# A change to a kernel

A Trainium2 kernel in Tile. Each change is traced through the code before it is run; then its result is given, and at the end why.

## The inputs

From the reference program:

~~~python
D_MODEL = 1024
BATCH = 1
SEQ = 256
DEPTH = 2
PLE_DIM = 256
HEAD_DIM = 64
DIFF_HEADS = 4
DSA_HEADS = 8
IDX_HEADS = 8
IDX_DIM = 64
TOPK_MAX = 256
N_GROUPS = 4
EXPERTS_PER_GROUP = 8
TOP_K_IN_GROUP = 2
D_EXPERT = 256
ROPE_THETA = 500000.0
ROT_DIM = HEAD_DIM // 4
Q_BLOCK = 128
LN_EPS = 1e-5
NEG_INF = -1e30
ALPHA = (2 * DEPTH) ** 0.25
BETA = (8 * DEPTH) ** -0.25
DIFF_WIDTH = DIFF_HEADS * 2 * HEAD_DIM
DSA_WIDTH = DSA_HEADS * HEAD_DIM
SPLIT_SIZES = (DIFF_WIDTH, DIFF_WIDTH, DIFF_WIDTH, DSA_WIDTH, DSA_WIDTH, DSA_WIDTH,
               IDX_HEADS * IDX_DIM, IDX_DIM, IDX_HEADS, D_MODEL, D_MODEL)
W_IN_COLS = sum(SPLIT_SIZES)
kernel_name = 'hybrid_diffattn_dsa_hiermoe_deepnorm'
_drawn_inputs = setup_inputs
def setup_inputs(seed: int = 0) -> dict:
    key = jax.random.key(seed)
    ks = jax.random.split(key, 24)
    L, D = DEPTH, D_MODEL
    G, E, F = N_GROUPS, EXPERTS_PER_GROUP, D_EXPERT
    nrm = lambda k, shape, scale: jax.random.normal(k, shape, jnp.float32) * scale
    return {
        'x': nrm(ks[0], (BATCH, SEQ, D), 1.0),
        'p': nrm(ks[1], (L, BATCH, SEQ, PLE_DIM), 1.0),
        'positions': jnp.broadcast_to(jnp.arange(SEQ, dtype=jnp.int32), (BATCH, SEQ)),
        'w_in': nrm(ks[2], (L, D, W_IN_COLS), D ** -0.5),
        'diff_lambda': nrm(ks[3], (L, 4, HEAD_DIM), 0.1),
        'diff_subln_g': 1.0 + nrm(ks[4], (L, 2 * HEAD_DIM), 0.01),
        'w_branch_diff': nrm(ks[5], (L, DIFF_WIDTH, D), DIFF_WIDTH ** -0.5),
        'w_branch_dsa': nrm(ks[6], (L, DSA_WIDTH, D), DSA_WIDTH ** -0.5),
        'w_out': nrm(ks[7], (L, D, D), BETA * D ** -0.5),
        'ln1_g': 1.0 + nrm(ks[8], (L, D), 0.01),
        'ln1_b': nrm(ks[9], (L, D), 0.01),
        'w_route_group': nrm(ks[10], (L, D, G), D ** -0.5),
        'b_route_group': nrm(ks[11], (L, G), 0.01),
        'w_route_expert': nrm(ks[12], (L, D, G * E), D ** -0.5),
        'b_route_expert': nrm(ks[13], (L, G * E), 0.01),
        'w_exp_gate': nrm(ks[14], (L, G, E, D, F), D ** -0.5),
        'w_exp_up': nrm(ks[15], (L, G, E, D, F), D ** -0.5),
        'w_exp_down': nrm(ks[16], (L, G, E, F, D), BETA * F ** -0.5),
        'w_ple': nrm(ks[17], (L, PLE_DIM, D), BETA * PLE_DIM ** -0.5),
        'w_ple_gate': nrm(ks[18], (L, D, D), D ** -0.5),
        'ln2_g': 1.0 + nrm(ks[19], (L, D), 0.01),
        'ln2_b': nrm(ks[20], (L, D), 0.01),
    }
def setup_inputs(seed=0):
    import zlib
    import numpy as np
    out = dict(_drawn_inputs(seed))
    spreads = {}
    factors = {'diff_lambda': 3.643,
     'diff_subln_g': 8.0,
     'ln1_g': 3.157,
     'ln1_b': 2.774,
     'b_route_group': 5.384,
     'b_route_expert': 6.103,
     'ln2_g': 3.479,
     'ln2_b': 3.238}
    for name, (base, spread) in spreads.items():
        noise = np.random.default_rng([zlib.crc32(name.encode()), seed]).standard_normal(out[name].shape)
        drawn = base * np.exp(spread * noise) if base else spread * noise
        out[name] = __import__('jax').numpy.asarray(drawn.astype(out[name].dtype))
    for name, factor in factors.items():
        out[name] = (out[name] * factor).astype(out[name].dtype)
    return out
~~~

## The kernel

This version passes the check below. Parts that the changes do not touch are left out, as marked.

~~~python
import math
from contextlib import ExitStack
import numpy as np
import concourse.bass as bass
import concourse.tile as tile
from concourse import mybir
from concourse.bass import ds
from concourse._compat import with_exitstack
F32 = mybir.dt.float32
F32R = mybir.dt.float32r
BF16 = mybir.dt.bfloat16
F16 = mybir.dt.float16
I32 = mybir.dt.int32
AF = mybir.ActivationFunctionType
OP = mybir.AluOpType
AX = mybir.AxisListType
PSUM = bass.MemoryType.PSUM
D = 1024
S = 256
DEPTH = 2
P = 128
KT = D // P
TT = S // P
HD = 64
ROT = 16
HALF = 8
THETA = 500000.0
TOPK = 64
NG, EPG = 4, 8
NE = NG * EPG
FE = 256
PLE = 256
EPS = 1e-5
NEG = -1e30
GONE = -3e38
TAKEN = -3.2e38
ALPHA = (2 * DEPTH) ** 0.25
FAR = 1000.0
NFIX = 6
NBIG = 12
SEC = ["iq", "sq", "sk", "sv", "dq", "dk", "dv", "ga0", "ga1", "gb0", "gb1"]
N_IN = 4 * len(SEC)
O_BR = N_IN
O_OUT = O_BR + 8
O_PLE = O_OUT + 8
O_PLG = O_PLE + 2
O_EXP = O_PLG + 8
N_SLOT = O_EXP + 6 * NE
class Arena:
    def __init__(self, n):
        self.n, self.clock, self.low = n, 0, n
        self.free_at = {b: b - n for b in range(n)}
    def take(self, load, young):
        assert self.free_at, "the arena is full"
        order = sorted(self.free_at, key=self.free_at.get)
        b = order[0] if load else order[max(0, len(order) - 1 - young)]
        del self.free_at[b]
        self.low = min(self.low, len(self.free_at))
        return b
    def give(self, b):
        self.clock += 1
        assert b not in self.free_at
        self.free_at[b] = self.clock
@with_exitstack
def tile_hybrid_trunk(ctx: ExitStack, tc: tile.TileContext, x_in, xT_in, pT_in, pos_in, ws, wik, wrt, lnv,
                      brt, lamv, sublnv, out, places=47, t2b=4, young=4, gsb=1, hTb=1, silb=2, nring=5, early=(4, 5, 6), nahead=4, apart=8, npre=36, wA=1, wB=1, wC=1, wD=1, wE=3, inorder=2, e0=2, e1=2,  nearly_=0, peng_=1, ifat=3, im=0, df=0, dh=15, nol=0, diag=1, rpool='0000', lastemb=1, lastat=6, pre_if=(4,5), npair=6, fh=False, fg=0, order=(0,1,2,6,3,7,4,8,5,9,10), engs=None, nemb=1, nwarm=9, nfine=2, nah=4, o1=False, o2=False, o3=True, o4=True, order2=True, pa=2, pb=7, f1=True):
    nc = tc.nc
    V, A, G = nc.vector, nc.scalar, nc.gpsimd
    class Tensor:
        last = None
        def matmul(self, *a, **k):
            self.last = nc.tensor.matmul(*a, **k)
        def transpose(self, *a, **k):
            self.last = nc.tensor.transpose(*a, **k)
    PE = Tensor()
    def behind(*instructions):
        c = ExitStack()
        for i in instructions:
            if i is not None:
                c.enter_context(tc.issue_after(i.ins))
        return c
    def in_turn():
        return tc.issue_after(PE.last.ins)
    cp = ctx.enter_context(tc.tile_pool(name="cp", bufs=1))
    wk = ctx.enter_context(tc.tile_pool(name="wk", bufs=2))
    ps = ctx.enter_context(tc.tile_pool(name="ps", bufs=4, space=PSUM))
    cnt = [0]
    def nm(s):
        cnt[0] += 1
        return f"{s}_{cnt[0]}"
    def acc():
        return ps.tile([P, 512], F32, tag="acc", bufs=4, name=nm("acc"))
    def bank():
        return ps.tile([P, 512], F32, tag="mm", bufs=4, name=nm("mm"))
    def wt(shape, dt, tag, bufs):
        return wk.tile(shape, dt, tag=tag, bufs=bufs, name=nm(tag))
    arena = Arena(places)
    class Held:
        def __init__(self, shape, dt=F32, load=False, place=None):
            self.b = arena.take(load, young) if place is None else place
            self.t = wk.tile([P, 1024], dt, tag=f"a{self.b}", bufs=1, name=nm("a"))
            if len(shape) == 2:
                names = "a b"
                self.v = self.t[:, :shape[0] * shape[1]].rearrange("p (a b) -> p a b", a=shape[0])
            else:
                self.v = self.t[:, :shape[0]]
        def free(self):
            arena.give(self.b)
    class Gathered:
        def __init__(self, held=True):
            self.h = Held([KT, P]) if held else None
            self.half = [self.h.v[:, 4 * i:4 * i + 4, :] if held else t2([P, 4, P]) for i in range(2)]
        def free(self):
            if self.h:
                self.h.free()
    def free(*hs):
        for h in hs:
            h.free()
    def load(l, i, shape):
        r = Held(shape, load=True)
        nc.sync.dma_start(r.t, ws[l, i])
        return r
    class Split:
        def __init__(self, nb):
            self.hi = [Held([4, S], F32R) for _ in range(nb // 4)]
            self.lo = [Held([4, S], F32R) for _ in range(nb // 4)]
        def get(self, k, t):
            ts = slice(t * P, (t + 1) * P)
            return self.hi[k // 4].v[:, k % 4, ts], self.lo[k // 4].v[:, k % 4, ts]
        def put(self, q, t, src):
            ts = slice(t * P, (t + 1) * P)
            split(self.hi[q].v[:, :, ts], self.lo[q].v[:, :, ts], src)
        def free(self):
            free(*self.hi, *self.lo)
    def t2(shape, dt=F32):
        return wt(shape, dt, "t2", t2b)
    def cuts(shape):
        t, at = t2(shape), [0]
        def cut(*shape, rows=P):
            n = math.prod(shape)
            c = t[:rows, at[0]:at[0] + n]
            at[0] += n
            assert at[0] <= 512
            names = "abc"[:len(shape)]
            return c.rearrange(f"p ({' '.join(names)}) -> p {' '.join(names)}", **dict(zip(names, shape)))
        return cut
    def bcast_load(src, offset, n, t):
        nc.sync.dma_start(t, bass.AP(tensor=src.tensor, offset=src.offset + offset, ap=[[0, P], [1, n]]))
    copied = [None, None]
    def split(hi, lo, src, eng=V):
        copied[0] = A.activation(hi, src, AF.Copy)
        copied[1] = eng.tensor_tensor(lo, src, hi, op=OP.subtract)
# ... lines 153 to 175 left out
    identr = cp.tile([P, P], F32R, name="identr")
    ident = identr.bitcast(F32)
    identb = cp.tile([P, P], BF16, name="identb")
    trib = cp.tile([P, P], BF16, name="trib")
    onesb = cp.tile([P, P], BF16, name="onesb")
    cmb = cp.tile([P, S], BF16, name="cmb")
    iom = cp.tile([P, P], F16, name="iom")
    kbon = cp.tile([P, NE], F32, name="kbon")
    few = cp.tile([P, 8], F32, name="few")
    kid, mhalf, nlams = few[:, 0:2], few[:, 2:6], few[:, 6:6 + DEPTH]
    cs = cp.tile([P, TT, HALF], F32, name="cs")
    sn = cp.tile([P, TT, HALF], F32, name="sn")
    def causal(t):
        return cmb[:, P * (TT - 1 - t):]
    def constants():
# ... lines 191 to 201 left out
        V.tensor_scalar(cmb, jpf, float(P), NEG, op0=OP.is_gt, op1=OP.mult)
# ... lines 203 to 222 left out
        V.tensor_scalar(kk, kk, magic, None, op0=OP.add)
# ... lines 224 to 229 left out
        PIF = 3.14159250259
# ... lines 231 to 234 left out
        V.tensor_tensor(ang, ang, kk, op=OP.max)
# ... lines 236 to 238 left out
    def factors(lv):
        cut = cuts([P, 512])
        lp, le = cut(DEPTH, 2, HD), cut(DEPTH, 2)
        lvv = lv.v.rearrange("p (l a b d) -> p l a b d", l=DEPTH, a=2, b=2)
        for l in range(DEPTH):
            V.tensor_tensor(lp[:, l], lvv[:, l, :, 0, :], lvv[:, l, :, 1, :], op=OP.mult)
        lv.free()
        V.tensor_reduce(le, lp, axis=AX.X, op=OP.add)
        A.activation(le, le, AF.Exp)
        V.tensor_tensor(nlams, le[:, :, 1], le[:, :, 0], op=OP.subtract)
        for l in range(DEPTH):
            V.tensor_scalar(nlams[:, l:l + 1], nlams[:, l:l + 1], -(0.8 - 0.6 * math.exp(-0.3 * l)), None, op0=OP.add)
    def mm3(o, xs, wh, wl, start, stop):
        PE.matmul(o, xs[0], wh, start=start, stop=False)
        PE.matmul(o, xs[0], wl, start=False, stop=False)
        PE.matmul(o, xs[1], wh, start=False, stop=stop)
    def parts(w, ring=None, eng=V, old=False):
        if ring:
            ring.append(ring.pop(0))
        r = Held([2, 512], F32R, load=old, place=ring[-1] if ring else None)
        split(r.v[:, 0, :], r.v[:, 1, :], w, eng)
        return r
    def proj(l, first, nk, xs, apart=0, ahead=(), ready=()):
        o = [acc() for _ in range(TT)]
        late = []
        def mm(t, kt, w):
            mm3(o[t], xs.get(kt, t), w.v[:, 0, :], w.v[:, 1, :], kt == 0, kt == nk - 1)
        for s in range(nk // 2):
# ... lines 267 to 282 left out
        for kt, w in late:
            mm(1, kt, w)
            w.free()
        return o
    def small_T(o, xs, kt, wh, wl):
        hi, lo = xs.hi[kt // 4].v[:, kt % 4, :], xs.lo[kt // 4].v[:, kt % 4, :]
        PE.matmul(o, wh, hi, start=kt == 0, stop=False)
        PE.matmul(o, wl, hi, start=False, stop=False)
        PE.matmul(o, wh, lo, start=False, stop=kt == KT - 1)
    def transpose4(src, xs, q, t):
        b = bank()
        for j in range(4):
            PE.transpose(b[:, j * P:(j + 1) * P], src[:, j * P:(j + 1) * P], ident)
        xs.put(q, t, b.rearrange("p (j q) -> p j q", j=4))
    def wide(i, l):
        r = Held([D])
        nc.sync.dma_start(r.v[0:1], lnv[l, i:i + 1])
        G.partition_broadcast(r.v, r.v[0:1])
        return r
    def halves(x):
        return [[x[t].v[:, h * 512:(h + 1) * 512] for h in range(2)] for t in range(TT)]
    class Norm:
        def __init__(self, z, y, g, b, done, resid=None):
            self.z, self.y, self.g, self.b, self.done, self.resid = z, y, g, b, done, resid
            self.st = wt([P, TT, 2, 6], F32, "st", 1)
            self.mv = wt([P, TT, 2], F32, "mv", 1)
            self.rs = wt([P, TT, 1], F32, "rs", 1)
        def stats(self, t):
            for h in range(2):
                if self.resid:
                    self.resid(t, h)
                V.bn_stats(self.st[:, t, h, :], self.z[t][h])
            V.bn_aggr(self.mv[:, t, :], self.st[:, t])
            V.tensor_scalar(self.rs[:, t], self.mv[:, t, 1:2], EPS, None, op0=OP.add)
            return G.tensor_tensor(self.rs[:, t], self.rs[:, t], mhalf[:, :1], op=OP.pow)
        def apply(self, t, ordered=False):
            i = None
            for h in range(2):
                c = slice(h * 512, (h + 1) * 512)
                y = self.y[t].v[:, c]
                with behind(i if ordered else None):
                    V.scalar_tensor_tensor(y, self.z[t][h], self.mv[:, t, 0:1], self.g[:, c], op0=OP.subtract, op1=OP.mult)
                i = V.scalar_tensor_tensor(y, y, self.rs[:, t], self.b[:, c], op0=OP.mult, op1=OP.add)
                self.done(t, h)
            return i
    def rope(q, nh, E):
        cb = cs[:, :, None, :].to_broadcast([P, TT, nh, HALF])
        sb = sn[:, :, None, :].to_broadcast([P, TT, nh, HALF])
        qa, qb = q[:, :, :, 0:HALF], q[:, :, :, HALF:ROT]
        r = t2([P, 4, TT, 8, HALF])
        E.tensor_tensor(r[:, 0, :, :nh], qa, cb, op=OP.mult)
        E.tensor_tensor(r[:, 1, :, :nh], qb, sb, op=OP.mult)
        E.tensor_tensor(r[:, 2, :, :nh], qb, cb, op=OP.mult)
        E.tensor_tensor(r[:, 3, :, :nh], qa, sb, op=OP.mult)
        E.tensor_tensor(qa, r[:, 0, :, :nh], r[:, 1, :, :nh], op=OP.subtract)
        E.tensor_tensor(qb, r[:, 2, :, :nh], r[:, 3, :, :nh], op=OP.add)
    def heads_T(o, scale, late=False):
        q, qT = Held([TT, 512]), Held([4, S])
        for t in range(TT):
            A.activation(q.v[:, t, :], o[t], AF.Copy)
        rope(q.v.rearrange("p t (h d) -> p t h d", d=HD), 8, V)
        def turned_():
            for t in range(TT):
                b = bank()
                for j in range(4):
                    PE.transpose(b[:, j * P:(j + 1) * P], q.v[:, t, j * P:(j + 1) * P], ident)
                A.activation(qT.v[:, :, t * P:(t + 1) * P], b.rearrange("p (j q) -> p j q", j=4), AF.Copy, scale=scale)
            q.free()
# ... lines 351 to 356 left out
    for l in range(DEPTH):
# ... lines 358 to 364 left out
        def index_key():
# ... lines 366 to 370 left out
            b = bank()
            for kt in range(KT):
                small_T(b[:72, :S], xT, kt, ikh.v[:, kt, :], ikl.v[:, kt, :])
            free(ikh, ikl)
            kw = t2([P, S])
            A.activation(kw[:72], b[:72, :S], AF.Copy)
            b = bank()
            for t in range(TT):
                PE.transpose(b[:, t * 72:(t + 1) * 72], kw[:72, t * P:(t + 1) * P], ident[:72, :72])
            ik = t2([P, TT, 2, HD])
            bv = b[:, :TT * 72].rearrange("p (t n) -> p t n", t=TT)
            A.activation(ik[:, :, 0, :], bv[:, :, :HD], AF.Copy)
            V.tensor_scalar(iw, bv[:, :, HD:], float(8 ** -0.5), None, op0=OP.mult)
            rope(ik[:, :, 0:1, :], 1, V)
            V.tensor_copy(ik[:, :, 1, :], ik[:, :, 0, :])
            b = bank()
            for t in range(TT):
                PE.transpose(b[:, t * P:(t + 1) * P], ik[:, t].rearrange("p a d -> p (a d)"), ident)
            A.activation(ikT, b[:, :S], AF.Copy)
        smask = wt([P, TT, S], BF16, "sil", silb)
        iw = wt([P, TT, 8], F32, "iw", 1)
        ikT = wt([P, S], F32, "hT", hTb)
        def index_mask(iq, t):
            nk = P * (t + 1)
            sc = t2([P, S])
            per = 512 // nk
            ts = slice(t * P, (t + 1) * P)
            first = True
            for h0 in range(0, 8, 2 * per):
                bb = [bank(), bank()]
                for i in range(per):
                    for s in range(2):
                        PE.matmul(bb[s][:, i * nk:(i + 1) * nk], iq.v[s * 64:(s + 1) * 64, h0 // 2 + i, ts],
                                  ikT[s * 64:(s + 1) * 64, :nk], start=True, stop=True)
                for s in range(2):
                    r = t2([P, 512])
                    A.activation(r, bb[s], AF.Relu, scale=float(HD ** -0.5))
                    for i in range(per):
                        h = h0 + 2 * i + s
                        V.scalar_tensor_tensor(sc[:, :nk], r[:, i * nk:(i + 1) * nk], iw[:, t, h:h + 1],
                                               causal(t) if first else sc[:, :nk], op0=OP.mult, op1=OP.add)
                        first = False
            m8 = wt([P, 8], F32, "m8", 2)
            for r in range(TOPK // 8):
# ... lines 415 to 418 left out
        def scores(qT, kT, t, j0, per, mask):
            nk = P * (t + 1)
            ts = slice(t * P, (t + 1) * P)
            bb = [bank(), bank()]
            n = mask.shape[-1]
            if n == nk:
                mk = mask[:, None, :].to_broadcast([P, per, nk])
                for s in range(2):
                    PE.matmul(bb[s].rearrange("p (a k) -> p a k", k=nk), identb, mk, start=True, stop=False)
            for i in range(per):
                for s in range(2):
                    PE.matmul(bb[s][:, i * nk:(i + 1) * nk], qT.v[s * 64:(s + 1) * 64, j0 + i, ts],
                              kT.v[s * 64:(s + 1) * 64, j0 + i, :nk], start=n < nk, stop=n == nk and i == per - 1)
                if n < nk:
                    for s in range(2):
                        PE.matmul(bb[s][:, (i + 1) * nk - n:(i + 1) * nk], identb, mask, start=False, stop=True)
            return bb
        def softmax_rows(b, per, nk, sums):
            mx = wt([P, 4], F32, "mx", 4)
            V.tensor_reduce(mx[:, :per], b.rearrange("p (a k) -> p a k", k=nk), axis=AX.X, op=OP.max, negate=True)
            e = t2([P, 512])
            for i in range(per):
                A.activation(e[:, i * nk:(i + 1) * nk], b[:, i * nk:(i + 1) * nk], AF.Exp, bias=mx[:, i:i + 1],
                             accum_out=sums[i])
            return e
        def keys_first(e, n):
            b = bank()
            for j in range(n):
                PE.transpose(b[:, j * P:(j + 1) * P], e[:, j * P:(j + 1) * P], ident)
            eT = t2([P, 512])
            A.activation(eT[:, :n * P], b[:, :n * P], AF.Copy)
            return eT
        def projected_values(o):
            r = Held([TT, 512])
            for t in range(TT):
                A.activation(r.v[:, t, :], o[t], AF.Copy)
            return r
        def sparse(sq, sk, sv, ybT, t):
            nk = P * (t + 1)
            per = 512 // nk
            sums = wt([P, 2, 4], F32, "sums", 2)
            yb = bank()
            for j0 in range(0, 4, per):
                bb = scores(sq, sk, t, j0, per, smask[:, t, :nk])
                eT = []
                for s in range(2):
                    e = softmax_rows(bb[s], per, nk, [sums[:, s, j0 + i:j0 + i + 1] for i in range(per)])
                    V.reciprocal(sums[:, s, j0:j0 + per], sums[:, s, j0:j0 + per])
                    for i in range(per):
                        c = slice(i * nk, (i + 1) * nk)
                        V.tensor_scalar(e[:, c], e[:, c], sums[:, s, j0 + i:j0 + i + 1], None, op0=OP.mult)
                    eT.append(keys_first(e, 4))
# ... lines 471 to 478 left out
        def diff(dq, dk, dv, yaT, t):
# ... lines 480 to 483 left out
            cf = wt([P, 4], F32, "cf", 2)
            ya = bank()
            for j0 in range(0, 4, per):
                bb = scores(dq, dk, t, j0, per, causal(t)[:, t * P:] if diag else causal(t))
                e0 = softmax_rows(bb[0], per, nk, [s0[:, j0 + i:j0 + i + 1] for i in range(per)])
                e1 = softmax_rows(bb[1], per, nk, [s1[:, j0 + i:j0 + i + 1] for i in range(per)])
                js = slice(j0, j0 + per)
                V.reciprocal(cf[:, js], s1[:, js])
                V.scalar_tensor_tensor(cf[:, js], cf[:, js], nlam, s0[:, js], op0=OP.mult, op1=OP.mult)
                for i in range(per):
                    c = slice(i * nk, (i + 1) * nk)
                    V.scalar_tensor_tensor(e0[:, c], e1[:, c], cf[:, j0 + i:j0 + i + 1], e0[:, c], op0=OP.mult,
                                           op1=OP.add)
# ... lines 497 to 504 left out
            if t == 0:
                with behind(i):
                    V.tensor_scalar(sg, sg, 1.0 - (0.8 - 0.6 * math.exp(-0.3 * l)), None, op0=OP.mult)
            y = t2([P, 512])
            yv = y.rearrange("p (h d) -> p h d", d=P)
            V.tensor_tensor(yv, ya.rearrange("p (h d) -> p h d", d=P), s0[:, :, None].to_broadcast([P, 4, P]),
                            op=OP.mult)
            y2 = t2([P, 512])
            V.tensor_tensor(y2, y, y, op=OP.mult)
            ms = wt([P, 4], F32, "ms", 2)
# ... lines 515 to 520 left out
        def gate(h, i):
            g = Held([TT, 512])
            o = proj(l, 28 + 8 * i + 4 * h, KT, xT)
            for t in range(TT):
                A.activation(g.v[:, t, :], o[t], AF.Sigmoid)
            return g
        qs = float(HD ** -0.5)
        index_key()
        def then(o, *qs):
            for q in qs:
                if hasattr(q, "later"):
                    with in_turn():
                        q.later()
            return o
# ... lines 535 to 538 left out
        if l == 0:
            lv = Held([DEPTH * 4 * HD])
            nc.sync.dma_start(lv.v, bass.AP(tensor=lamv.tensor, offset=lamv.offset, ap=[[0, P], [1, DEPTH * 4 * HD]]))
        sk = heads_T(then(proj(l, 8, KT, xT), sq), 1.0, dh & 2)
        if im >= 1: index_mask(iq, 0)
# ... lines 544 to 557 left out
        yaT = Split(4)
        gs = wt([P, TT, P], F32, "gs", gsb)
        sg, br = gs[:, 0, :], gs[:, 1, :36]
        bcast_load(brt, l * 36, 36, br)
        bcast_load(sublnv, l * P, P, sg)
# ... lines 563 to 567 left out
        pT = wt([P, 2, S], F32, "pT", 1)
        nc.sync.dma_start(pT, pT_in[l])
        if l == 0:
            x = [Held([D], load=True) for _ in range(TT)]
            for t in range(TT):
                nc.sync.dma_start(x[t].v, x_in[:, t, :])
        gates.append(gate(1, 0))
        later[0]()
# ... lines 576 to 579 left out
        for h in range(2):
            o = proj(l, O_BR + 4 * h + 2, 4, ybT)
            ms = [t2([P, 512]) for _ in range(TT)]
            for t in range(TT):
                V.tensor_tensor(ms[t], o[t], gates[2 * h + 1].v[:, t, :], op=OP.mult)
            o = proj(l, O_BR + 4 * h, 4, yaT)
            for t in range(TT):
                m = t2([P, 512])
                V.tensor_tensor(m, o[t], gates[2 * h].v[:, t, :], op=OP.mult)
                V.tensor_tensor(m, m, ms[t], op=OP.add)
# ... lines 590 to 593 left out
        lng, lnb = wide(0, l), wide(1, l)
        wr36 = Held([KT, 36])
        nc.sync.dma_start(wr36.v, wrt[l])
        o = [None, None]
        for h in range(2):
# ... lines 599 to 605 left out
        def add_mix(t, h):
            xv = x[t].v[:, h * 512:(h + 1) * 512]
            V.scalar_tensor_tensor(xv, xv, ALPHA, o[h][t], op0=OP.mult, op1=OP.add)
        wple = {}
        class Embed:
            def __init__(self, q):
                self.q = q
                self.w = [load(l, O_PLG + 2 * q + k4, [4, 256]) for k4 in range(2)]
                if q % 2 == 0:
                    wple[q // 2] = load(l, O_PLE + q // 2, [4, 256])
            def run(self, t):
                self.products(t)
                self.gate()
                self.add(t)
            def products(self, t, some=range(KT + 2)):
                q, ts = self.q, slice(t * P, (t + 1) * P)
                if 0 in some:
                    self.b = bank()
                b = self.b
                for k in some:
                    if k < KT:
                        PE.matmul(b[:, :256], xtT[k // 4].v[:, k % 4, ts], self.w[k // 4].v[:, k % 4, :], start=k == 0,
                                  stop=False)
                    else:
                        PE.matmul(b[:, 256:], pT[:, k - KT, ts], wple[q // 2].v[:, 2 * (q % 2) + k - KT, :], start=False,
                                  stop=k == KT + 1)
            def gate(self):
                b = self.b
                g = wt([P, 256], F32, "sil", silb)
                A.activation(g, b[:, :256], AF.Sigmoid)
                V.tensor_tensor(g, g, b[:, 256:], op=OP.mult)
                e = t2([P, 2, 256], F32R)
                split(e[:, 0, :], e[:, 1, :], g)
                self.e = e
            def add(self, t):
                q, e = self.q, self.e
                yq = ya[t][q // 2][:, (q % 2) * 256:(q % 2 + 1) * 256]
                for i in range(2):
                    PE.matmul(yq, identr, e[:, i, :], start=False, stop=False)
                if t == TT - 1:
                    free(*self.w)
                    if q % 2:
                        wple[q // 2].free()
        xtT = [Held([4, S]) for _ in range(2)]
        logits = bank()
        ya = [[acc() for _ in range(2)] for _ in range(TT)]
        alphai = wt([P, 2 * P], F32, "hT", hTb)[:, :P]
        V.tensor_scalar(alphai, ident, ALPHA, None, op0=OP.mult)
        emb = {0: Embed(0)}
        def turn(t, h):
            b = bank()
            for j in range(4):
                PE.transpose(b[:, j * P:(j + 1) * P], x[t].v[:, h * 512 + j * P:h * 512 + (j + 1) * P], ident)
            A.activation(xtT[h].v[:, :, t * P:(t + 1) * P], b.rearrange("p (j q) -> p j q", j=4), AF.Copy)
        def route(t, some=range(KT)):
            for k in some:
                PE.matmul(logits[:, t * 36:(t + 1) * 36], xtT[k // 4].v[:, k % 4, t * P:(t + 1) * P], wr36.v[:, k, :],
                          start=k == 0, stop=k == KT - 1)
        def residual(t, h):
            PE.matmul(ya[t][h], alphai, x[t].v[:, h * 512:(h + 1) * 512], start=True, stop=False)
        def normed(t, h):
            if t == 0:
# ... lines 668 to 673 left out
            else:
# ... lines 675 to 679 left out
                if wD > wC:
                    with in_turn():
                        emb[0].products(0, range(wC, wD))
        norm = Norm(halves(x), x, lng.v, lnb.v, normed, add_mix)
        for t in range(TT):
            norm.stats(t)
# ... lines 686 to 711 left out
        V.tensor_tensor(el4, el4, ohb, op=OP.mult)
# ... lines 713 to 721 left out
        V.tensor_scalar(two, two, TAKEN, None, op0=OP.is_equal)
# ... lines 723 to 725 left out
        cw = wt([P, TT, NE], F32, "cw", 1)
        posm = wt([P, TT, NE], F32, "posm", 1)
        def places_of(b, mask, cols):
            n = cols.stop - cols.start
            PE.matmul(b[:, 0:n], trib, mask[:, 0, :], start=True, stop=True)
            PE.matmul(b[:, n:2 * n], onesb, mask[:, 0, :], start=True, stop=False)
            PE.matmul(b[:, n:2 * n], trib, mask[:, 1, :], start=False, stop=True)
            V.scalar_tensor_tensor(posm[:, :, cols], mask, -FAR, b[:, :2 * n].rearrange("p (t e) -> p t e", t=TT),
                                   op0=OP.mult, op1=OP.add)
        groups = [[(r, 2, 64)] for r in range(0, 2 * npair, 2)]
        small = NBIG
        for r in range(2 * npair, NBIG):
            n = min(2, NE - small)
            groups.append([(r, 1, 64)] + ([(small, n, 32)] if n else []))
            small += n
        while small < NE:
            n = min(4, NE - small)
            groups.append([(small, n, 32)])
            small += n
        if order:
            groups = [groups[i] for i in order]
        def experts(gi):
            c = 0
            for r, n, w in groups[gi]:
                for i in range(n):
                    yield r + i, slice(c, c + w)
                    c += w
        def gather(gs, xg, halves=(0, 1)):
            for k4 in halves:
                b = bank()
                for k in range(4):
                    ks = slice((4 * k4 + k) * P, (4 * k4 + k + 1) * P)
                    for t in range(TT):
                        PE.matmul(b[:, k * P:(k + 1) * P], x[t].v[:, ks], gs[:, t, :], start=t == 0, stop=t == TT - 1)
                A.activation(xg.half[k4], b.rearrange("p (k s) -> p k s", k=4), AF.Copy)
        def ways(gs, weights, sT):
            b = bank()
            for t in range(TT):
                PE.transpose(b[:, t * P:(t + 1) * P], gs[:, t, :], ident)
            c = 2 * P
            for w in weights:
                n = w.shape[-1]
                for t in range(TT):
                    PE.matmul(b[:, c:c + n], gs[:, t, :], w[:, t, :], start=t == 0, stop=t == TT - 1)
                c += n
            V.tensor_copy(sT, b[:, :2 * P].rearrange("p (t q) -> p t q", t=TT))
            return b[:, 2 * P:c]
        marked = [None]
        def marks_of(gi):
            gs = wt([P, TT, P], F32, "gs", gsb)
            c = 0
            for r, n, w in groups[gi]:
                marked[0] = V.tensor_tensor(gs[:, :, c:c + n * w].rearrange("p t (e s) -> p t e s", e=n),
                                            iom[:, None, None, :w].to_broadcast([P, TT, n, w]),
                                            posm[:, :, r:r + n, None].to_broadcast([P, TT, n, w]), op=OP.is_equal)
                c += n * w
            return gs
        def ways_of(gi, gs):
            sT = wt([P, TT, P], F32R, "sT", 2)
            bw = ways(gs, [cw[:, :, r:r + n] for r, n, w in groups[gi]], sT)
            wsl = wt([P, 1], F32, "wsl", 3)
            for i, (r, sl) in enumerate(experts(gi)):
                V.tensor_copy(wsl[sl], bw[sl, i:i + 1])
            return sT, wsl
        def slots_of(gi):
            gs, xg = marks_of(gi), Gathered(gi >= fg)
            gather(gs, xg)
            return xg, *ways_of(gi, gs)
        b = bank()
        places = bank()
        with in_turn():
            for t in range(TT):
                PE.matmul(b[:NE, 0:NE], onesb[:, :NE], mkf[:, t, :], start=t == 0, stop=t == TT - 1)
            for t in range(TT):
                PE.matmul(b[:NE, NE:NE + 2], mkf[:, t, :], onesb[:, :2], start=t == 0, stop=t == TT - 1)
        with in_turn():
            places_of(places, mkf[:, :, :NFIX], slice(0, NFIX))
        gs = marks_of(0)
        with tc.issue_after(marked[0].ins):
            e8 = cut(TT, 8)
            V.tensor_scalar(mxr[:, 2, :], m8[:, :, 0], -1.0, None, op0=OP.mult)
            for t in range(TT):
                A.activation(e8[:, t, :], el[:, t, :], AF.Exp, bias=mxr[:, 2, t:t + 1])
            w8 = cut(TT, EPG)
            V.tensor_tensor(w8, e8, two, op=OP.mult)
            V.tensor_reduce(mxr[:, 3, :], w8, axis=AX.X, op=OP.add)
            V.tensor_tensor(mxr[:, 3, :], mxr[:, 3, :], mxr[:, 1, :], op=OP.mult)
            V.reciprocal(mxr[:, 3, :], mxr[:, 3, :])
            comb = cut(TT, NG, EPG)
            for t in range(TT):
                V.scalar_tensor_tensor(comb[:, t], w8[:, t, None, :].to_broadcast([P, NG, EPG]), mxr[:, 3, t:t + 1],
                                       ohb[:, t], op0=OP.mult, op1=OP.mult)
            cbf = comb.rearrange("p t g e -> p t (g e)")
            first = Gathered(fh)
            key = cut(NE, rows=NE)
            V.scalar_tensor_tensor(key, b[:NE, 0:NE], float(NE), kbon[:NE], op0=OP.mult, op1=OP.add)
            kcol = cut(3, rows=NE)
            V.tensor_copy(kcol[:, 0:1], b[:NE, NE:NE + 1])
            V.scalar_tensor_tensor(kcol[:, 1:2], kcol[:, 0:1], float(NE), kid[:NE, 1:2], op0=OP.mult, op1=OP.add)
            V.tensor_scalar(key, key, kcol[:, 1:2], None, op0=OP.is_gt)
            V.tensor_reduce(kcol[:, 2:3], key, axis=AX.X, op=OP.add)
            perm = cut(NE, rows=NE)
            V.tensor_scalar(perm, iom[:NE, :NE], FAR, kcol[:, 2:3], op0=OP.add, op1=OP.is_equal)
            V.tensor_copy(cw[:, :, :NFIX], cbf[:, :, :NFIX])
        with in_turn():
            emb[0].products(0, range(wD, wE))
        with in_turn():
            gather(gs, first, (0,))
        b = bank()
        with in_turn():
            PE.matmul(b[0:1, 2 * NE:3 * NE], kid[:NE, 0:1], perm, start=True, stop=True)
            PE.matmul(b[0:1, 3 * NE:4 * NE], kcol[:, 0:1], perm, start=True, stop=True)
        ids = wt([1, NE + 1], I32, "ids", 1)
        cmi = ids[:, NE:]
        V.tensor_copy(ids[:, :NE], b[0:1, 2 * NE:3 * NE])
        over = cut(NE, rows=1)
        for c, n in (slice(0, NBIG), 64.0), (slice(NBIG, NE), 32.0):
            V.tensor_scalar(over[:, c], b[0:1, 3 * NE + c.start:3 * NE + c.stop], n, None, op0=OP.subtract)
        with in_turn():
            b2 = bank()
            for t in range(TT):
                PE.transpose(b2[:NE, t * P:(t + 1) * P], cbf[:, t, :], ident)
            combT = wt([P, S], F32, "hT", hTb)[:NE]
            A.activation(combT, b2[:NE, :S], AF.Copy)
        cmx = cut(1, rows=1)
        V.tensor_reduce(cmx, over, axis=AX.X, op=OP.max)
        V.tensor_scalar(cmx, cmx, 0.0, None, op0=OP.max)
        V.tensor_copy(cmi, cmx)
        mks = cut(TT, NE // 2).bitcast(BF16)
        def between():
            with in_turn():
                gather(gs, first, (1,))
            with in_turn():
                for t in range(TT):
                    PE.matmul(b[:, t * NE:(t + 1) * NE], combT[:, t * P:(t + 1) * P], perm, start=True, stop=True)
            with in_turn():
                r = ways_of(0, gs)
            ranked = el4.rearrange("p t g e -> p t (g e)")
            V.tensor_copy(ranked, b[:, :2 * NE].rearrange("p (t e) -> p t e", t=TT))
            V.tensor_scalar(mks, ranked, 0.0, None, op0=OP.is_gt)
            V.tensor_copy(cw[:, :, NFIX:], ranked[:, :, NFIX:])
            return r
        ranks, fetched = {}, {}
        def fetch(r, j):
            if r >= NFIX and r not in ranks:
                ranks[r] = nc.sync.value_load(ids[0:1, r:r + 1], min_val=0, max_val=NE - 1)
            fetched[r, j] = Held([2, 512], load=True)
            if r < NFIX:
                src = ws[l, O_EXP + 6 * r + j]
            else:
                src = ws[l, ds(O_EXP + 6 * ranks[r] + j, 1)].rearrange("o p n -> (o p) n")
            nc.sync.dma_start(fetched[r, j].t, src)
        def weights_of(gi, js):
            for j in js:
                for r, _ in experts(gi):
                    if (r, j) not in fetched:
                        fetch(r, j)
            return [[fetched.pop((r, j)) for r, _ in experts(gi)] for j in js]
        def hidden_act(gu, wsl, sil):
            A.activation(sil, gu[:, :FE], AF.Sigmoid)
            V.scalar_tensor_tensor(sil, sil, wsl, gu[:, :FE], op0=OP.mult, op1=OP.mult)
            V.tensor_tensor(sil, sil, gu[:, FE:], op=OP.mult)
            return sil
        def turned(sil, hT):
            b = bank()
            for f in range(2):
                PE.transpose(b[:, f * P:(f + 1) * P], sil[:, f * P:(f + 1) * P], ident)
            hT = hT.rearrange("p (f s) -> p f s", f=2)
            A.activation(hT, b[:, :2 * P].rearrange("p (f s) -> p f s", f=2), AF.Copy)
            return hT
        def halves_of(yp):
            y = t2([P, 512], F32R), t2([P, 512], F32R)
            split(*y, yp)
            return y
        def combine(y, sT, h, t, stop=False):
            PE.matmul(ya[t][h], sT[:, t, :], y[0], start=False, stop=False)
            PE.matmul(ya[t][h], sT[:, t, :], y[1], start=False, stop=stop)
        def rest(r, start, chunks):
            er = nc.sync.value_load(ids[0:1, ds(r, 1)], min_val=0, max_val=NE - 1)
            def weights(j):
                w = Held([2, 512])
                nc.sync.dma_start(w.t, ws[l, ds(O_EXP + 6 * er + j, 1)].rearrange("o p n -> (o p) n"))
                return w
            pe_ = wt([P, 2, TT, 1], F32, "ce", 1)
            pe_, ce = pe_[:, 0], pe_[:, 1]
            V.tensor_copy(pe_, posm[:, :, ds(r, 1)])
            V.tensor_copy(ce, cw[:, :, ds(r, 1)])
            for c in range(chunks):
                g1 = wt([P, TT, P], F32, "gs", gsb)
                for t in range(TT):
                    V.tensor_scalar(g1[:, t, :], iom, float(start + P * c), pe_[:, t, :], op0=OP.add, op1=OP.is_equal)
                xg = Gathered()
                gather(g1, xg)
                sT = t2([P, TT, P], F32R)
                bw = ways(g1, [ce], sT)
                wsl = wt([P, 1], F32, "wsl", 3)
                V.tensor_copy(wsl, bw)
                gu = bank()
                for j in range(4):
                    w = weights(j)
                    for k in range(2):
                        kt = 2 * j + k
                        PE.matmul(gu, xg.half[kt // 4][:, kt % 4, :], w.v[:, k, :], start=kt == 0, stop=kt == KT - 1)
                    w.free()
                xg.free()
                hT = turned(hidden_act(gu, wsl, t2([P, FE])), t2([P, 2 * P]))
                yp = [bank() for _ in range(2)]
                for f in range(2):
                    w = weights(4 + f)
                    for h in range(2):
                        PE.matmul(yp[h], hT[:, f, :], w.v[:, h, :], start=f == 0, stop=f == 1)
                    w.free()
                for h in range(2):
                    y = halves_of(yp[h])
                    for t in range(TT):
                        combine(y, sT, h, t)
        for gi in range(len(groups)):
            for j in range(6):
                for r, _ in experts(gi):
                    if r < NFIX:
                        fetch(r, j)
        for q in range(1, 1 + nemb):
            emb[q] = Embed(q)
        def strips(gi):
            for i, (_, sl) in enumerate(experts(gi)):
                for c in range(sl.start, sl.stop, 32):
                    yield i, slice(c, c + 32)
        def front(gi, xg, sT, wsl, between=None):
            wr = weights_of(gi, range(4))
            gu = bank()
            for kt in range(KT):
                for i, sl in strips(gi):
                    PE.matmul(gu[sl, :], xg.half[kt // 4][:, kt % 4, sl], wr[kt // 2][i].v[:, kt % 2, :],
                              start=kt == 0, stop=kt == KT - 1)
                if kt % 2:
                    free(*wr[kt // 2])
                if kt == KT // 2 - 1 and between:
                    sT, wsl = between()
            xg.free()
            return hidden_act(gu, wsl, wt([P, FE], F32, "sil", silb)), sT
        def back(gi, hT):
            ysplit.clear()
            ysplits.clear()
            wr = weights_of(gi, range(4, 6))
            if gi == last and l < DEPTH - 1:
                ahead.extend(load(l + 1, i, [2, 512]) for i in range(len(ahead), KT // 2))
                ready.extend(parts(r.v[:, k, :], eng=G) for r in ahead[:nearly] for k in range(2))
            ys = []
            for h in range(2):
                yp = bank()
                for f in range(2):
                    for i, sl in strips(gi):
                        PE.matmul(yp[sl, :], hT[:, f, sl], wr[f][i].v[:, h, :], start=f == 0, stop=f == 1)
                ys.append(halves_of(yp))
                ysplits.append(copied[0])
                ysplit.append(copied[1])
            free(*wr[0], *wr[1])
            return ys
        last = len(groups) - 1
        ysplit, ysplits, powers = [], [], []
        with in_turn():
            sil, sT = front(0, first, None, None, between)
        others = bank()
        with in_turn():
            places_of(others, mks[:, :, NFIX:], slice(NFIX, NE))
        def embeds(gi):
            if gi == e1:
                emb[0].products(0, range(wE, KT + 2))
                emb[0].gate()
                emb[0].add(0)
            if gi == e0:
                emb[0].run(1)
            if gi in early:
                q = 1 + early.index(gi)
                if q not in emb:
                    emb[q] = Embed(q)
                emb[q].run(0)
                if q < 3:
                    emb[q].run(1)
            if gi == lastat and (l == DEPTH - 1 or lastemb == 2):
                emb[3].run(1)
        def leftover(most):
            with tc.If(most > 0):
                with tc.For_i(0, NBIG, 1) as r:
                    rest(r, 64, 2)
                with tc.For_i(NBIG, NE, 1) as r:
                    rest(r, 32, 1)
        with in_turn():
            hT = turned(sil, wt([P, 2 * P], F32, "hT", hTb))
        with in_turn():
            slots = slots_of(1)
        for gi in range(len(groups)):
            if gi == ifat:
                most = nc.values_load(cmi[0:1, 0:1], min_val=0, max_val=S)
            here = lambda: tc.manual_schedule(engines={mybir.EngineType.PE})
            with here():
                after = front(gi + 1, *slots) if gi < last else None
            if gi == ifat:
                leftover(most)
            with here():
                ys = back(gi, hT)
                if gi + 2 <= last:
                    marks, slots = marks_of(gi + 2), Gathered(gi + 2 >= fg)
                    gather(marks, slots)
                if gi < last:
                    hT = turned(after[0], wt([P, 2 * P], F32, "hT", hTb))
                    for h in range(2):
                        for t in range(TT):
                            combine(ys[h], sT, h, t)
                    sT = after[1]
                embeds(gi)
                if gi + 2 <= last:
                    slots = slots, *ways_of(gi + 2, marks)
            if gi == last - 1:
                lng, lnb = wide(2, l), wide(3, l)
                xn = [Held([D]) for _ in range(TT)]
                if l < DEPTH - 1:
                    xT = Split(KT)
        free(*xtT)
        def finish(t, h):
            c = slice(h * 512, (h + 1) * 512)
            if l < DEPTH - 1:
                transpose4(xn[t].v[:, c], xT, h, t)
            else:
                nc.sync.dma_start(out[:, t, c], xn[t].v[:, c])
        norm = Norm(ya, xn, lng.v, lnb.v, finish)
        ends = []
        for t in range(TT):
            if t == 1 and l < DEPTH - 1 and lastemb < 2:
                with behind(ends[0] if f1 else None):
                    emb[3].gate()
                emb[3].add(1)
            for h in range(2):
                combine(ys[h], sT, h, t, True)
            if t == 0 and l < DEPTH - 1 and lastemb < 2:
                emb[3].products(1)
# ... lines 1062 to 1074 left out
def lay_out(inputs):
# ... lines 1076 to 1080 left out
    off["ga0"], off["ga1"], off["gb0"], off["gb1"] = off["ga"], off["ga"] + 512, off["gb"], off["gb"] + 512
    ws = np.empty((DEPTH, N_SLOT, P, 1024), np.float32)
    wik = np.empty((DEPTH, P, KT, 72), np.float32)
    wrt = np.empty((DEPTH, P, KT, 36), np.float32)
    def rows(w):
        return w.reshape(-1, 2, P, w.shape[-1]).transpose(0, 2, 1, 3).reshape(-1, P, 1024)
    for l in range(DEPTH):
        for i, s in enumerate(SEC):
            ws[l, 4 * i:4 * i + 4] = rows(w_in[l][:, off[s]:off[s] + 512])
        for h in range(2):
            c = slice(h * 512, (h + 1) * 512)
            ws[l, O_BR + 4 * h:O_BR + 4 * h + 2] = rows(f["w_branch_diff"][l][:, c])
            ws[l, O_BR + 4 * h + 2:O_BR + 4 * h + 4] = rows(f["w_branch_dsa"][l][:, c])
            ws[l, O_OUT + 4 * h:O_OUT + 4 * h + 4] = rows(f["w_out"][l][:, c])
        ws[l, O_PLE:O_PLE + 2] = f["w_ple"][l].reshape(2, P, 2, 2, 256).transpose(2, 1, 3, 0, 4).reshape(2, P, 1024)
        g = f["w_ple_gate"][l].reshape(2, 4, P, 4, 256)
        ws[l, O_PLG:O_PLG + 8] = g.transpose(3, 0, 2, 1, 4).reshape(8, P, 1024)
        e = ws[l, O_EXP:].reshape(NE, 6, P, 1024)
        gu = e[:, :4].reshape(NE, 4, P, 2, 2, FE)
        for j, n in enumerate(("w_exp_gate", "w_exp_up")):
            gu[:, :, :, :, j, :] = f[n][l].reshape(NE, 4, 2, P, FE).transpose(0, 1, 3, 2, 4)
        e[:, 4:] = f["w_exp_down"][l].reshape(NE, 2, P, D)
        wik[l] = w_in[l][:, off["ik"]:off["ik"] + 72].reshape(KT, P, 72).transpose(1, 0, 2)
        wrt[l] = np.concatenate([f["w_route_group"][l], f["w_route_expert"][l]], axis=1).reshape(KT, P, 36).transpose(1, 0, 2)
    return {
# ... lines 1106 to 1108 left out
        "pos_in": np.ascontiguousarray(f["positions"].reshape(TT, P).T),
        "ws": ws,
        "wik": wik,
        "wrt": wrt,
# ... lines 1113 to 1117 left out
def kernel(**inputs):
# ... lines 1119 to 1121 left out
    from concourse.bass_utils import run_bass_kernel_spmd as _run
    nc = _bacc.Bacc("TRN2", target_bir_lowering=False, num_devices=1)
    arrays = lay_out(inputs)
    args = [nc.dram_tensor(n, a.shape, _mybir.dt.from_np(a.dtype), kind="ExternalInput").ap() for n, a in arrays.items()]
    o = nc.dram_tensor("out", (P, TT, D), _mybir.dt.float32, kind="ExternalOutput").ap()
# ... lines 1127 to 1132 left out
~~~

## The check

Each version is built for the chip and then run in the instruction-level simulator with its race detector on. The run must end, and the outputs must be finite and agree with the reference within bounds. A version can fail by a data race, a semaphore race, a deadlock, NaN or inf, wrong values, a read of memory that it has not written, or a refusal by the build. The simulator fills memory that was never written with NaN and refuses most reads of bytes that still belong to an earlier tile. Tile gives a tile its slot at its first write; tiles of one tag take their slots in the order in which the code first writes them, while other ready work may be reordered; a deadlock over slots is found when the kernel is built. The race detector takes semaphore waits and drains, with what follows from them, as order. Queue order serves between TensorE's matmuls and transposes, except in the row-tile case below; on another engine it does not order a compute instruction's write after an earlier compute instruction's read, whatever the distance. It also counts as data races, when nothing orders them, two engines on one PSUM bank and 32-partition quadrant, reads included; two matmuls from different row tiles of one tiling mode into one bank and quadrant; and two Pool instructions in which different Q7 cores both read or both write the same 16 partitions, the cores being counted from each operand's start partition. A wait on an engine's compute instruction covers its earlier compute instructions. Most reads of SBUF or PSUM bytes last written under another tensor's name are refused, padding included.

## Change 1, to the kernel above

~~~diff
--- before.py
+++ after.py
@@ -750,14 +750,13 @@
                 for i in range(n):
                     yield r + i, slice(c, c + w)
                     c += w
-        def gather(gs, xg, halves=(0, 1)):
-            for k4 in halves:
-                b = bank()
-                for k in range(4):
-                    ks = slice((4 * k4 + k) * P, (4 * k4 + k + 1) * P)
-                    for t in range(TT):
-                        PE.matmul(b[:, k * P:(k + 1) * P], x[t].v[:, ks], gs[:, t, :], start=t == 0, stop=t == TT - 1)
-                A.activation(xg.half[k4], b.rearrange("p (k s) -> p k s", k=4), AF.Copy)
+        def gather(gs, xg, k4):
+            b = bank()
+            for k in range(4):
+                ks = slice((4 * k4 + k) * P, (4 * k4 + k + 1) * P)
+                for t in range(TT):
+                    PE.matmul(b[:, k * P:(k + 1) * P], x[t].v[:, ks], gs[:, t, :], start=t == 0, stop=t == TT - 1)
+            A.activation(xg, b.rearrange("p (k s) -> p k s", k=4), AF.Copy)
         def ways(gs, weights, sT):
             b = bank()
             for t in range(TT):
@@ -789,7 +788,8 @@
             return sT, wsl
         def slots_of(gi):
             gs, xg = marks_of(gi), Gathered(gi >= fg)
-            gather(gs, xg)
+            for k4 in range(2):
+                gather(gs, xg.half[k4], k4)
             return xg, *ways_of(gi, gs)
         b = bank()
         places = bank()
@@ -830,7 +830,7 @@
         with in_turn():
             emb[0].products(0, range(wD, wE))
         with in_turn():
-            gather(gs, first, (0,))
+            gather(gs, first.half[0], 0)
         b = bank()
         with in_turn():
             PE.matmul(b[0:1, 2 * NE:3 * NE], kid[:NE, 0:1], perm, start=True, stop=True)
@@ -854,7 +854,7 @@
         mks = cut(TT, NE // 2).bitcast(BF16)
         def between():
             with in_turn():
-                gather(gs, first, (1,))
+                gather(gs, first.half[1], 1)
             with in_turn():
                 for t in range(TT):
                     PE.matmul(b[:, t * NE:(t + 1) * NE], combT[:, t * P:(t + 1) * P], perm, start=True, stop=True)
@@ -902,9 +902,10 @@
             PE.matmul(ya[t][h], sT[:, t, :], y[1], start=False, stop=stop)
         def rest(r, start, chunks):
             er = nc.sync.value_load(ids[0:1, ds(r, 1)], min_val=0, max_val=NE - 1)
-            def weights(j):
-                w = Held([2, 512])
-                nc.sync.dma_start(w.t, ws[l, ds(O_EXP + 6 * er + j, 1)].rearrange("o p n -> (o p) n"))
+            def weights(j, k):
+                w = t2([P, 512])
+                src = ws[l, ds(O_EXP + 6 * er + j, 1), :, k * 512:(k + 1) * 512]
+                nc.sync.dma_start(w, src.rearrange("o p n -> (o p) n"))
                 return w
             pe_ = wt([P, 2, TT, 1], F32, "ce", 1)
             pe_, ce = pe_[:, 0], pe_[:, 1]
@@ -914,27 +915,21 @@
                 g1 = wt([P, TT, P], F32, "gs", gsb)
                 for t in range(TT):
                     V.tensor_scalar(g1[:, t, :], iom, float(start + P * c), pe_[:, t, :], op0=OP.add, op1=OP.is_equal)
-                xg = Gathered()
-                gather(g1, xg)
                 sT = t2([P, TT, P], F32R)
-                bw = ways(g1, [ce], sT)
                 wsl = wt([P, 1], F32, "wsl", 3)
-                V.tensor_copy(wsl, bw)
+                V.tensor_copy(wsl, ways(g1, [ce], sT))
                 gu = bank()
-                for j in range(4):
-                    w = weights(j)
-                    for k in range(2):
-                        kt = 2 * j + k
-                        PE.matmul(gu, xg.half[kt // 4][:, kt % 4, :], w.v[:, k, :], start=kt == 0, stop=kt == KT - 1)
-                    w.free()
-                xg.free()
-                hT = turned(hidden_act(gu, wsl, t2([P, FE])), t2([P, 2 * P]))
+                for k4 in range(2):
+                    xg = t2([P, 4, P])
+                    gather(g1, xg, k4)
+                    for k in range(4):
+                        kt = 4 * k4 + k
+                        PE.matmul(gu, xg[:, k, :], weights(kt // 2, kt % 2), start=kt == 0, stop=kt == KT - 1)
+                hT = turned(hidden_act(gu, wsl, wt([P, FE], F32, "sil", silb)), t2([P, 2 * P]))
                 yp = [bank() for _ in range(2)]
                 for f in range(2):
-                    w = weights(4 + f)
                     for h in range(2):
-                        PE.matmul(yp[h], hT[:, f, :], w.v[:, h, :], start=f == 0, stop=f == 1)
-                    w.free()
+                        PE.matmul(yp[h], hT[:, f, :], weights(4 + f, h), start=f == 0, stop=f == 1)
                 for h in range(2):
                     y = halves_of(yp[h])
                     for t in range(TT):
@@ -1005,7 +1000,7 @@
             if gi == lastat and (l == DEPTH - 1 or lastemb == 2):
                 emb[3].run(1)
         def leftover(most):
-            with tc.If(most > 0):
+            with tc.If(most > 0, preferred_fallthrough_block=False):
                 with tc.For_i(0, NBIG, 1) as r:
                     rest(r, 64, 2)
                 with tc.For_i(NBIG, NE, 1) as r:
@@ -1026,7 +1021,8 @@
                 ys = back(gi, hT)
                 if gi + 2 <= last:
                     marks, slots = marks_of(gi + 2), Gathered(gi + 2 >= fg)
-                    gather(marks, slots)
+                    for k4 in range(2):
+                        gather(marks, slots.half[k4], k4)
                 if gi < last:
                     hT = turned(after[0], wt([P, 2 * P], F32, "hT", hTb))
                     for h in range(2):
~~~

### Trace

1. The diff, hunk by hunk.
- `gather` takes one half `k4` and a destination AP; one "mm" bank per call.
- `slots_of`, the `first.half[0]` call, `between` and the main loop pass `half[k4]` and `k4`.
- `weights(j, k)` in `rest` loads a [P, 512] column slice into tag "t2" (`t2b=4`) instead of an arena place.
- The body of `rest`: `xg` moves from the arena to "t2", `ways` comes before the gathers, and `sil` moves from "t2" to tag "sil" (`silb=2`).
- `tc.If` gains `preferred_fallthrough_block=False`.

2. The `gather` rewrites outside `rest`. For `k4` = 0 and 1 the slices `ks` cover columns 0..511 and 512..1023 of `x[t]`, and `A.activation(xg, ...)` writes the same `half[k4]`. The order of banks and instructions is the old one, so these four call sites emit the same program.

3. Weight indices. `kt` = 0 gives `weights(0, 0)`, `kt` = 3 gives (1, 1), `kt` = 7 gives (3, 1). The old view `w.v[:, k, :]` was columns k·512..(k+1)·512 of slot j, which is the new slice. For the down projection, `weights(4 + f, h)` equals the old `w.v[:, h, :]`. The source after `rearrange("o p n -> (o p) n")` is [128, 512] with o of size 1, fp32 on both sides, with runs of 2048 bytes on the sync queue and no cast. The operands match.

4. Tag "t2" inside one chunk. The tiles are first written in this order: `sT` (in `ways`), xg0, w0..w3, xg1, w4..w7, `hT`, wd0..wd3, then y0, y1 for h = 0 and y0, y1 for h = 1. `sT` is read by `combine` at the end, so it holds one slot throughout.
- xg0 takes a second slot. w0 and w1 take the third and fourth. w0 is released by the matmul of `kt` = 0, which needs only xg0 and w0, so w2 proceeds, then w3.
- xg1 needs a slot released by w2, xg0 or w3, all freed by matmuls that TensorE has before the second gather.
- In the last phases the set is `sT`, `hT` and weights, then `sT`, y0, y1.

The least live count is 3 per phase. The old body also needed 3: `sT`, `sil`, `hT`, then `sT`, y0, y1.

5. Are "t2" tiles from outside live across the `If`? At `gi == ifat` = 3, `leftover` runs after `front(4, *slots)`. `ys` of the previous trip was consumed by `combine` in trip 2. The `e` tiles of `emb[0]` are consumed in `add` in trip 2 (`e0 = e1 = 2`). The `cut` tile holding `mks` and `perm` is last read by `places_of(others, ...)` before the loop. With `fg=0` every `Gathered(gi >= fg)` is held in the arena, and `first` is consumed in `front(0)`. In the printed lines all four slots are free; lines 686 to 725, which set up that `cut`, are left out. One slot of slack remains, so no cycle forms on "t2".

6. Tag "sil", newly used inside the `If`. Can the body get a slot? The tiles in code order:
- `smask`: read by `sparse` and `scores` in the attention part, dead before the experts.
- `front(0)` gives sil0, read by `turned(sil, ...)` before the loop.
- Trip gi: `front(gi + 1)` gives sil(gi+1), read by `turned(after[0], ...)` in the same trip, after the `If`.
- `embeds(2)`: `gate()` takes g twice, each read last by `split` in that same call.

At trip 3 only sil4 is live across the `If`, read after it. The second slot is free once the last g of trip 2 is released, which depends on nothing inside the `If`. The body's tile is written by `A.activation(sil, gu[:, :FE], AF.Sigmoid)` and released after the two transposes in `turned`. With `chunks` = 2, the second chunk's tile waits on the first chunk's transposes, which come earlier on TensorE. Two tiles fit two slots exactly, with no slack.

7. Size of "sil". [P, 256] fp32 is 1024 bytes per partition, the same as `smask` at 2·256·2 = 1024 bytes. The tag does not grow. On "t2", [P, 512] and [P, 4, P] fp32 are 2048 bytes, the size already used. The arena still declares places by tag and loses only some uses inside the `If`.

8. Removed arena traffic. `rest` no longer calls `arena.take` or `give`, so `clock` and `free_at` differ after trip 3 and later `Held` tiles land in other places. Could a later tile take a place whose holder is still to be read? `take` draws only from `free_at`, filled by `free()`, and no `free` outside `rest` moved. Demand falls, so "the arena is full" cannot newly fire. Each place has `bufs=1`, so Tile makes the new write wait on the release. One possible cycle is an early DMA that waits for a place whose release depends on work behind that DMA. The releasing reads precede the new load in code order, and so do the loads feeding them.

9. PSUM tag "mm", four banks. Old order per chunk: two gather banks, `ways`, `gu`, `turned`, two `yp`. New order: `ways`, then `gu` declared, gather0, gather1, `turned`, two `yp`. First writes run `ways`, gather0, `gu`, gather1. `gu` is now open across gather1: two banks live at once. Banks live across the `If`: the `gu` of `front(4)` is read out by `hidden_act`, the bank of `ways_of` by the `wsl` copies, and `Embed.b` by `gate`. The peak is two, as `yp` already needed.

10. Accumulation flags. `gu` starts at `kt` = 0 and stops at `kt` = 7. Between `kt` = 3 and 4, gather1 issues `start=True` matmuls. The Trainium skill, "PSUM — Partial Sum Buffer", states that such a matmul clears the written-bits of its own bank only. `b = bank()` is a separate live tile from `gu` and has its own bank, so the partial sum survives. Within gather, each column block finishes t = 0 and 1 before the next start.

11. Reads before writes. `ways` reads `g1` and `ce`, both written above it by VectorE. `wsl` is copied from the bank after `V.tensor_copy(sT, ...)`, on the same engine as before. `xg` is written whole (4·128 columns) before `xg[:, k, :]` is read. `w` is written whole by its DMA. All are ordinary tiles, and Tile tracks the DMA's write after the earlier matmul's read through the slot release. Tag "gs" has one buffer: `g1` is now last read by gather1 instead of `ways`, and the outer `marks` of trip 2 are finished by `ways_of(4, marks)`.

12. Does the branch run? `most` is the largest excess over 64 or 32 tokens. 256 tokens with two experts each give 512 assignments over 32 experts, a mean of 16, skewed by the biases, so it may be 0. Steps 3 to 11 hold either way. On `preferred_fallthrough_block` the Trainium skill does not say; a refusal of that keyword cannot be derived from the printed lines.

13. Weighing. No fault is certain. The possible ones, in the order they would be met: a refusal of the new keyword at build, then a slot deadlock on "sil" or "t2" inside the `If`. The riskiest new access is the "sil" tile in `rest`, closed by `silb=2` with only `after[0]` live across `leftover(most)`. The version is expected to pass.

Verdict before the run: it passes the check (chance of passing: 77 in 100).

### Result

The version deadlocked.

~~~text
DeadlockException: Deadlock detected!
Tile a_1135_5733 (needed by I-5734, InstDMACopy from kernel.py::121) is waiting for a slot of tag 'a3' of pool 'wk' (bufs=1); all of that tag's slots are held by a_277_1487.
Tile a_1138_5753 (needed by I-5754, InstDMACopy from kernel.py::121) is waiting for a slot of tag 'a37' of pool 'wk' (bufs=1); all of that tag's slots are held by a_278_1488.
Tile pT_1197_6028 (needed by I-6029, InstDMACopy from kernel.py::569) is waiting for a slot of tag 'pT' of pool 'wk' (bufs=1); all of that tag's slots are held by pT_276_1485.
Tile a_793_4010 (needed by I-4011, InstDMACopy from kernel.py::121) is waiting for a slot of tag 'a30' of pool 'wk' (bufs=1); all of that tag's slots are held by a_459_2308.
Tile a_794_4012 (needed by I-4013, InstDMACopy from kernel.py::121) is waiting for a slot of tag 'a38' of pool 'wk' (bufs=1); all of that tag's slots are held by a_460_2310.
Tile a_1045_5292 (needed by I-5293, InstDMACopy from kernel.py::121) is waiting for a slot of tag 'a46' of pool 'wk' (bufs=1); all of that tag's slots are held by a_391_2069.
Tile a_1048_5312 (needed by I-5313, InstDMACopy from kernel.py::121) is waiting for a slot of tag 'a19' of pool 'wk' (bufs=1); all of that tag's slots are held by a_392_2070.
Tile sil_577_3038 (needed by I-2954, BassTileConditionalBlock from kernel.py::1003) is waiting for a slot of tag 'sil' of pool 'wk' (bufs=2); only 1 of that tag's slots is held (by sil_558_2949), but this control-flow block can't start until as many are free as its body uses.
If the tiles on a line above must be live at the same time, raise bufs= for their tag or give some of them another tag.
  line 1123, in kernel: with _tile.TileContext(nc) as tc:
~~~

## Why change 1 failed

Another version passed the same check. Against the failing version:

~~~diff
--- before.py
+++ after.py
@@ -925,7 +925,7 @@
                     for k in range(4):
                         kt = 4 * k4 + k
                         PE.matmul(gu, xg[:, k, :], weights(kt // 2, kt % 2), start=kt == 0, stop=kt == KT - 1)
-                hT = turned(hidden_act(gu, wsl, wt([P, FE], F32, "sil", silb)), t2([P, 2 * P]))
+                hT = turned(hidden_act(gu, wsl, t2([P, FE])), t2([P, 2 * P]))
                 yp = [bank() for _ in range(2)]
                 for f in range(2):
                     for h in range(2):
~~~

The cause is the new `wt([P, FE], F32, "sil", silb)` in `rest`, which runs inside `tc.If`. The deciding rule comes from the message: the block "can't start until as many are free as its body uses".

The body writes three "sil" tiles: two in `rest(r, 64, 2)` and one in `rest(r, 32, 1)`. With `silb=2` it likely counts as using both slots. At `gi == ifat` = 3, `front(gi + 1, *slots)` has just written a "sil" tile, likely `sil_558_2949`. Its last reader is `turned(after[0], ...)`, after `leftover(most)`. The block waits for two free slots, one is held, and its release lies behind the block. The waits on the arena tags and on 'pT' likely follow: their holders are released only after the block.

The repair restores `t2([P, FE])`. The body then takes nothing from "sil", and no printed "t2" tile stays live across the block. This cures the cycle. The outer "sil" tile also crosses the block in the passing kernel, where it was harmless because `rest` did not use that tag.

The build stops at `with _tile.TileContext(nc) as tc:`.

On a chip. The build stops while the instructions are being ordered, so no program exists and nothing reaches a chip.

The trace in hindsight. Step 6 found the right tag and the right holder, "only sil4 is live across the `If`", then closed wrongly: "Two tiles fit two slots exactly, with no slack." It assumed that tiles inside the block take slots one at a time, like straight-line code. A conditional block is scheduled as one unit and needs its slots free at entry. The printed code gave the count: three "sil" tiles in the body, `silb=2`, and `after[0]` read only after `leftover(most)`. Step 6 counted two chunks and left out `rest(r, 32, 1)`.

Steps 4 and 5 used the same model for "t2". The "one slot of slack" was beside the point. What counts is that no outer "t2" tile was live at entry. Step 13 named the slot deadlock on "sil" as possible and its tile as the riskiest access, then repeated the error of step 6 by calling it closed by `silb=2`. It listed the keyword `preferred_fallthrough_block=False` first in the order met; the passing version has it. It also has the arena change of step 8.

To carry over. When a change moves a tile inside a `tc.If` body to another tag, count the slots of that tag that the whole body uses, up to `bufs`, and add the outer tiles of the tag that are written before the block, are not used in its body, and whose release lies behind it. Where the body does not use those outer tiles and their last reads stay behind the block, the sum must not exceed `bufs`.
